# A change to a kernel

A Trainium2 kernel in raw Bass. Each change is traced through the code before it is run; then its result is given, and at the end why.

## The inputs

From the reference program:

~~~python
D_MODEL = 1024
BATCH = 1
SEQ = 256
DEPTH = 1
ATTN_HEADS = 8
ATTN_HEAD_DIM = 64
ATTN_WIDTH = ATTN_HEADS * ATTN_HEAD_DIM
MOBA_BLOCK = 256
MOBA_TOP_K = 3
Q_BLOCK = 128
MLSTM_HEADS = 4
MLSTM_HEAD_DIM = 128
MLSTM_WIDTH = MLSTM_HEADS * MLSTM_HEAD_DIM
MLSTM_CHUNK = 128
CONV_WIDTH = 4
FFN_HIDDEN = -(-8 * D_MODEL // (3 * 256)) * 256
NORM_EPS = 1e-6
IN_SPLITS = (ATTN_WIDTH, ATTN_WIDTH, ATTN_WIDTH,
             MLSTM_WIDTH, MLSTM_WIDTH, MLSTM_WIDTH, MLSTM_WIDTH,
             MLSTM_HEADS, MLSTM_HEADS, D_MODEL, D_MODEL)
IN_WIDTH = sum(IN_SPLITS)
kernel_name = 'hybrid_moba_mlstm_swiglu'
_drawn_inputs = setup_inputs
def setup_inputs(seed: int = 0) -> dict:
    key = jax.random.key(seed)
    ks = jax.random.split(key, 16)
    f32 = jnp.float32
    nrm = lambda k, shp: jax.random.normal(k, shp, f32)
    return {
        'x': nrm(ks[0], (BATCH, SEQ, D_MODEL)),
        'mix_norm_g': 1.0 + 0.02 * nrm(ks[1], (DEPTH, D_MODEL)),
        'w_in': nrm(ks[2], (DEPTH, D_MODEL, IN_WIDTH)) * D_MODEL ** -0.5,
        'conv_qk': nrm(ks[3], (DEPTH, CONV_WIDTH, 2 * MLSTM_WIDTH)) * CONV_WIDTH ** -0.5,
        'b_igate': 0.1 * nrm(ks[4], (DEPTH, MLSTM_HEADS)),
        'b_fgate': jnp.linspace(3.0, 6.0, MLSTM_HEADS, dtype=f32)[None, :] + 0.1 * nrm(ks[5], (DEPTH, MLSTM_HEADS)),
        'mlstm_norm_g': 1.0 + 0.02 * nrm(ks[6], (DEPTH, MLSTM_WIDTH)),
        'w_out_attn': nrm(ks[7], (DEPTH, ATTN_WIDTH, D_MODEL)) * ATTN_WIDTH ** -0.5,
        'w_out_mlstm': nrm(ks[8], (DEPTH, MLSTM_WIDTH, D_MODEL)) * MLSTM_WIDTH ** -0.5,
        'w_o': nrm(ks[9], (DEPTH, D_MODEL, D_MODEL)) * D_MODEL ** -0.5,
        'ffn_norm_g': 1.0 + 0.02 * nrm(ks[10], (DEPTH, D_MODEL)),
        'w_ffn_gate': nrm(ks[11], (DEPTH, D_MODEL, FFN_HIDDEN)) * D_MODEL ** -0.5,
        'w_ffn_up': nrm(ks[12], (DEPTH, D_MODEL, FFN_HIDDEN)) * D_MODEL ** -0.5,
        'w_ffn_down': nrm(ks[13], (DEPTH, FFN_HIDDEN, D_MODEL)) * FFN_HIDDEN ** -0.5,
        'final_norm_g': 1.0 + 0.02 * nrm(ks[14], (D_MODEL,)),
    }
def setup_inputs(seed=0):
    import zlib
    import numpy as np
    out = dict(_drawn_inputs(seed))
    spreads = {}
    factors = {'mix_norm_g': 2.738,
     'b_igate': 64.0,
     'mlstm_norm_g': 5.43,
     'ffn_norm_g': 4.402,
     'final_norm_g': 8.265}
    for name, (base, spread) in spreads.items():
        noise = np.random.default_rng([zlib.crc32(name.encode()), seed]).standard_normal(out[name].shape)
        drawn = base * np.exp(spread * noise) if base else spread * noise
        out[name] = jnp.asarray(drawn.astype(out[name].dtype))
    for name, factor in factors.items():
        out[name] = (out[name] * factor).astype(out[name].dtype)
    return out
~~~

## The kernel

This version passes the check below. Parts that the changes do not touch are left out, as marked.

~~~python
from contextlib import ExitStack
import concourse.bass as bass
from concourse import mybir
ALU = mybir.AluOpType
ACT = mybir.ActivationFunctionType
F32 = mybir.dt.float32
F32R = mybir.dt.float32r
BF16 = mybir.dt.bfloat16
P = 128
S = 256
T = S // P
D = 1024
KT = D // P
H_A, D_A = 8, 64
H_M, D_M = 4, 128
# ... lines 16 to 27 left out
CH = 2048
RAW = 3
RING = 6
BLOCKS = [Q_M, K_M, Q_A, K_A, V_A, V_M, O_M, G_A, G_A + 512, G_M, G_M + 512]
FEATURE_MAJOR = 4
GATES = 7
NB = len(BLOCKS)
C_OUT = 2 * NB
# ... lines 36 to 43 stand in the diff
WARM = 23
# ... lines 45 to 82 stand in the diff
    out_d = out[0].rearrange("(t p) n -> p t n", p=P)
    w_in_k = w_in[0].rearrange("(k p) n -> p k n", p=P)
    wo_k = w_o[0].rearrange("(k p) n -> p k n", p=P)
    woa_k = w_out_attn[0].rearrange("(k p) n -> p k n", p=P)
    wom_k = w_out_mlstm[0].rearrange("(k p) n -> p k n", p=P)
    gate_k = w_ffn_gate[0].rearrange("(k p) n -> p k n", p=P)
    up_k = w_ffn_up[0].rearrange("(k p) n -> p k n", p=P)
    down_k = w_ffn_down[0].rearrange("(k p) n -> p k n", p=P)
    with ExitStack() as ctx:
# ... lines 92 to 96 left out
        w_hi = sb("w_hi", [P, RING, CH], F32R)
        w_lo = sb("w_lo", [P, RING, CH], F32R)
        hT = sb("hT", [P, KT, 2, S], F32R)
        hT_hi, hT_lo = hT[:, :, 0, :], hT[:, :, 1, :]
        yT_hi = sb("yT_hi", [P, 8, S], F32R)
        yT_lo = sb("yT_lo", [P, 8, S], F32R)
        x_sb = sb("x_sb", [P, T * D])
        region_a = sb("region_a", [P, T * D])
        region_b = sb("region_b", [P, T * D])
# ... lines 106 to 115 left out
        hS = nc.alloc_sbuf_tensor_at("hS", [P, 2, 4, 512], F32R, offset=at_w_ml)
        assert nc.sbuf_base - at_w_ml == 2 * 4 * 512 * 4 and at_w_ml - at_v_att == CH * 4
        hid_n = sb("hid_n", [P, 512])
# ... lines 119 to 143 left out
        gate0, up0, gate1, up1 = (region_a[:, 512 * n:512 * (n + 1)] for n in range(4))
# ... lines 145 to 166 left out
        pa = ctx.enter_context(nc.psum_tensor("pa", [P, 4, 512], F32))
# ... lines 168 to 170 left out
        def pT_of(p):
            if p % 2 == 0:
                return pT
            return (region_a, region_b)[p // 2][:, 0:768].rearrange("p (e n) -> p e n", e=2)
# ... lines 175 to 177 left out
                return pa[:, 0:2, 2 * n:3 * n]
            return pa[:, (3, 0, 1)[h], 0:2 * n].rearrange("p (t n) -> p t n", t=T)
# ... lines 180 to 193 stand in the diff
        gain_loaded = sem("gain_loaded")
        gain_turned = sem("gain_turned")
# ... lines 196 to 206 left out
        chunk_loaded = [sem(f"chunk_loaded{s}") for s in range(RAW + 1)]
        hi_ready = sem("hi_ready")
        lo_ready = sem("lo_ready")
        chunk_used = sem("chunk_used")
# ... lines 211 to 226 left out
        normed = sem("normed")
# ... lines 228 to 287 left out
        plain_silu = sem("plain_silu")
        plain_prod = sem("plain_prod")
        plain_turned = sem("plain_turned")
        plain_hi_set = sem("plain_hi_set")
        plain_lo_set = sem("plain_lo_set")
        h_copied = sem("h_copied")
        h_summed = sem("h_summed")
        hS_hi_set = sem("hS_hi_set")
        hS_lo_set = sem("hS_lo_set")
        w_summed = sem("w_summed")
        part_kept = sem("part_kept")
        part_added = sem("part_added")
        set_silu = sem("set_silu")
        set_prod = sem("set_prod")
        set_turned = sem("set_turned")
        set_hi_set = sem("set_hi_set")
        set_lo_set = sem("set_lo_set")
# ... lines 305 to 316 left out
        def chunk_source(c):
            if c < C_OUT:
                b, h = divmod(c, 2)
# ... lines 320 to 322 left out
            if c < C_WO:
                m, n = divmod(c - C_OUT, 2)
                return (woa_k, wom_k)[m][:, :, 512 * n:512 * (n + 1)]
# ... lines 326 to 345 stand in the diff
        @block.sync
        def _(sp):
            def load(c, src):
                if c >= RAW:
                    sp.wait_ge(lo_ready, c - RAW + 1)
                if c == RAW:
                    sp.wait_ge(first_half_lo, 1)
                if c == 0:
                    sp.dma_start(as_source(w_raw[:, 0, 0:CH // 2], src), src[:, 0:2]).then_inc(first_half_loaded, 16)
                    sp.dma_start(as_source(w_raw[:, 0, CH // 2:CH], src), src[:, 2:4]).then_inc(chunk_loaded[0], 16)
                else:
                    sp.dma_start(as_source(w_raw[:, c % RAW, :], src), src).then_inc(chunk_loaded[c % RAW], 16)
            sp.dma_start(x_t[:, 0], x_d[:, 0]).then_inc(x_loaded[0], 16)
            sp.dma_start(x_t[:, 1], x_d[:, 1]).then_inc(x_loaded[1], 16)
            for c in range(C_FFN + 4):
                load(c, chunk_source(c))
                if c == 1:
                    with nc.allow_non_contiguous_dma(reason="four biases"):
                        sp.dma_start(b_if[:, 0:1], b_igate.rearrange("a h -> h a")).then_inc(bif_loaded, 16)
                        sp.dma_start(b_if[:, 1:2], b_fgate.rearrange("a h -> h a")).then_inc(bif_loaded, 16)
                    with nc.allow_non_contiguous_dma(reason="eight gate columns"):
                        sp.dma_start(wif_raw, w_in_k[:, :, I_M:I_M + 2 * H_M]).then_inc(wif_loaded, 16)
                if c == 25:
                    sp.wait_ge(prob_turned, H_A // 2)
                    sp.dma_start(x_sb[:, :].rearrange("p (t n) -> p t n", t=T), x_d).then_inc(x_reloaded, 16)
                    sp.wait_ge(pv_done, H_A // 2)
                    sp.dma_start(gain_ffn, ffn_norm_g[0:1, :].to_broadcast([P, D])).then_inc(gain_ffn_loaded, 16)
# ... lines 373 to 402 stand in the diff
            sp.wait_ge(stored, 16 * 4)
        @block.gpsimd
        def _(pool):
# ... lines 406 to 446 left out
            for lo in (0, 256):
                part = alibi[:, :, lo:lo + 128]
# ... lines 449 to 452 left out
            for lo in (0, 256):
                part = wm[:, :, lo:lo + 128]
# ... lines 455 to 474 left out
        def _(act):
# ... lines 476 to 523 left out
            def softmax_exp(p):
                act.wait_ge(nsmax_set, p + 1)
                for e in range(2):
                    for lo, hi, q in ((0, 128, 0), (128, 384, 1)):
                        n = 4 * p + 2 * e + q
                        part = prob[:, p % 2, e, lo:hi]
# ... lines 530 to 583 left out
            for c in range(C_OUT):
# ... lines 585 to 596 left out
                if c == 5:
# ... lines 598 to 608 left out
                    for n in range(4):
                        act.wait_ge(conv_step, 6 * (n + 1))
                        nc.scalar.activation(qk_m[:, 2 * n:2 * n + 2, :], qk_m[:, 2 * n:2 * n + 2, :],
                                             ACT.Silu).then_inc(silu_done, 1)
# ... lines 613 to 645 left out
                elif c == 7:
                    copy_rest(7)
                    act.wait_ge(exp_m_done, 1)
                    nc.scalar.activation(e_rows[0:H_M, :], row_e, ACT.Copy).then_inc(erow_hi_set, 1)
# ... lines 650 to 668 left out
            split_hi(C_FFN + 1)
# ... lines 670 to 672 left out
            split_hi(C_FFN + 2)
            turn_hi(6, 0, (pa[:, 0, :], pa[:, 1, :]))
            square(3, 0, x2_ready, 3)
            split_hi(C_FFN + 3)
            act.wait_ge(x2_ready, 4)
            act.wait_ge(sumsq_done, 3)
# ... lines 679 to 751 stand in the diff
                    act.wait_ge(x3_squares, n)
                nc.scalar.activation(o_sb[:, 0:cols.stop - cols.start], x_t[:, n // 2, cols], ACT.Square, scale=D ** -0.5,
                                     accum_out=sumsq[:, 8 + n:9 + n]).then_inc(x3_squares, 1)
            def out_scale(t, h, ready, gain_parts):
                act.wait_ge(gained[2 * t + h], gain_parts)
                act.wait_ge(rstd_done, 5 + t)
                nc.scalar.activation(rb_t[:, t, HALVES[h]], rb_t[:, t, HALVES[h]], ACT.Copy, scale=rstd[:, 4 + t:5 + t]
# ... lines 759 to 773 left out
        def _(dve):
# ... lines 775 to 779 left out
            def split_lo(c):
                dve.wait_ge(hi_ready, c + 1)
                nc.vector.tensor_tensor(w_lo[:, slot_of(c), :], w_raw[:, c % RAW, :],
                                        w_hi[:, slot_of(c), :].bitcast(F32), ALU.subtract).then_inc(lo_ready, 1)
            def turn_lo(e, t, banks):
                for b, bank in enumerate(banks):
                    dve.wait_ge(hT_hi_set, 2 * e + b + 1)
                    part = (slice(None), slice(4 * b, 4 * b + 4), slice(t * P, (t + 1) * P))
                    nc.vector.tensor_tensor(hT_lo[part], bank.rearrange("p (k n) -> p k n", k=4),
                                            hT_hi[part].bitcast(F32), ALU.subtract).then_inc(hT_lo_set, 1)
# ... lines 790 to 812 left out
            def score_w(h):
# ... lines 814 to 816 left out
                nc.vector.scalar_tensor_tensor(out=wm[:, h, :], in0=pa[:, h, 0:384], scalar=D_M ** -0.5,
                                               in1=wm[:, h, :], op0=ALU.mult, op1=ALU.mult).then_inc(w_ready, 1)
# ... lines 819 to 834 left out
            def prob_scale(p):
                dve.wait_ge(exp_done, p + 1)
                link(nc.vector.reciprocal(sinv[:, 4 * p:4 * p + 4], ssum[:, 4 * p:4 * p + 4]))
                for e in range(2):
                    for lo, hi, q in ((0, 128, 0), (128, 384, 1)):
                        n = 4 * p + 2 * e + q
                        part = prob[:, p % 2, e, lo:hi]
# ... lines 842 to 854 left out
            def head_out(h):
# ... lines 856 to 866 left out
                for t in range(T):
                    part = o_t[:, t, h * D_M:(h + 1) * D_M]
# ... lines 869 to 879 left out
            def merge(t, n):
# ... lines 881 to 887 left out
                part = (slice(None), t, slice(512 * n, 512 * (n + 1)))
# ... lines 889 to 962 left out
            for c in range(C_OUT):
# ... lines 964 to 1033 left out
                if c == 20:
                    dve.wait_ge(lnr_set, 1)
                    dve.wait_ge(var_set, H_M)
                    for h in range(H_M):
                        for t in range(T):
                            part = o_t[:, t, h * D_M:(h + 1) * D_M]
# ... lines 1040 to 1044 left out
                if c == 3:
                    dve.wait_ge(cols_turned, 1)
                    nc.vector.tensor_scalar(rcol[:, 0:8], pa[:, 0, 0:8], -1.0, None, ALU.mult).then_inc(rcol_set, 1)
# ... lines 1048 to 1086 left out
            residual(1, 0, pp[:, 2, :], chunk_used, C_WO + 3, x2_ready)
            residual(1, 1, pp[:, 3, :], chunk_used, C_WO + 4, x2_ready)
            dve.wait_ge(x2_ready, 4)
            dve.wait_ge(sumsq_done, 3)
            nc.vector.tensor_tensor_reduce(
                out=o_sb[:, 512:512 + D // 4], in0=x_t[:, 1, QUARTERS[3]], in1=x_t[:, 1, QUARTERS[3]], scale=1.0 / D,
                scalar=sumsq[:, 6:7], op0=ALU.mult, op1=ALU.add, accum_out=meansq[:, 3:4]).then_inc(x2_rest_square, 1)
            dve.wait_ge(x2_rest_square, 1)
            dve.wait_ge(sumsq_done, 4)
            nc.vector.scalar_tensor_tensor(out=meansq[:, 3:4], in0=sumsq[:, 7:8], scalar=EPS, in1=meansq[:, 3:4],
# ... lines 1097 to 1102 stand in the diff
            dve.wait_ge(h_summed, 1)
# ... lines 1104 to 1208 stand in the diff
            nc.vector.tensor_tensor(rb_t[:, 0, HALVES[0]], x_t[:, 0, HALVES[0]], gain_fin[:, HALVES[0]], ALU.mult
                                    ).then_inc(gained[0], 1)
# ... lines 1211 to 1214 left out
            nc.vector.tensor_tensor(rb_t[:, 0, HALVES[1]], x_t[:, 0, HALVES[1]], gain_fin[:, HALVES[1]], ALU.mult
# ... lines 1216 to 1218 left out
            last = (slice(None), 1, QUARTERS[3])
            dve.wait_ge(x3_part_done, 1)
            dve.wait_ge(ffn_out_done, 5)
            nc.vector.tensor_tensor(x_t[last], pa[:, 0, 0:D // 4], x_t[last], ALU.add).then_inc(x3_done[3], 1)
            dve.wait_ge(x3_done[3], 1)
            dve.wait_ge(x3_squares, 3)
            nc.vector.tensor_tensor_reduce(
                out=o_sb[:, 512:512 + D // 4], in0=x_t[last], in1=x_t[last], scale=1.0 / D, scalar=sumsq[:, 10:11],
                op0=ALU.mult, op1=ALU.add, accum_out=meansq[:, 5:6]).then_inc(x3_rest_square, 1)
# ... lines 1228 to 1239 left out
        def _(pe):
# ... lines 1241 to 1258 left out
            def token_product(o, aT_hi, aT_lo, k, t, w, s, start, stop):
                tok = slice(t * P, (t + 1) * P)
                mm(o, aT_hi[:, k, tok], w_hi[:, s, w], start=start, stop=False)
                mm(o, aT_lo[:, k, tok], w_hi[:, s, w], start=False, stop=False)
                return mm(o, aT_hi[:, k, tok], w_lo[:, s, w], start=False, stop=stop)
            def turn(src, banks, halves):
                for b, bank in enumerate(banks):
                    pe.wait_ge(normed, halves + b + 1)
# ... lines 1267 to 1347 left out
            def pv(p):
# ... lines 1349 to 1351 left out
                if p < 2:
                    first, second = (va_first[:, 2 * p + t, :] for t in range(T))
                else:
                    first, second = (pa[:, 2, (2 * (p - 2) + t) * P:(2 * (p - 2) + t + 1) * P] for t in range(T))
# ... lines 1356 to 1456 left out
            def turn_merged(t, banks):
                for n, bank in enumerate(banks):
                    pe.wait_ge(merged, 2 * t + n + 1)
                    for k in range(4):
                        part = ra_t[:, t, 512 * n + k * P:512 * n + (k + 1) * P]
                        ins = nc.tensor.transpose(bank[:, k * P:(k + 1) * P], part, ident[:, :])
                    ins.then_inc(turned, 1)
            for m, t in ((0, 0), (0, 1), (1, 0), (1, 1)):
# ... lines 1465 to 1473 left out
                for n in range(2):
                    c = C_OUT + 2 * m + n
                    pe.wait_ge(lo_ready, c + 1)
# ... lines 1477 to 1479 left out
                    ins.then_inc((mixed, chunk_used)[t], 1)
                    if m == 1 and t == 1 and n == 0:
                        turn_merged(0, (pa[:, 0, :], pa[:, 1, :]))
            for t in range(T):
                for h in range(2):
# ... lines 1485 to 1487 left out
                    for n in range(2):
# ... lines 1489 to 1491 left out
                        pe.wait_ge(lo_ready, c + 1)
                        for k in range(4):
                            ins = token_product((pa, pp)[t][:, 2 + n, :], hT_hi, hT_lo, 4 * h + k, t,
                                                slice(512 * k, 512 * (k + 1)), slot_of(c),
                                                h == 0 and k == 0, h == 1 and k == 3)
                        if t == 1:
# ... lines 1498 to 1514 stand in the diff
                    if n == 0 and t == 0 and k == 4:
                        turn(rb_t[:, 1], (pp[:, 0, :], pp[:, 1, :]), 2)
                if t == 1:
                    ins.then_inc(chunk_used, 2)
            def plain_turn(n):
                pe.wait_ge(plain_prod, n + 1)
                for f in range(2):
                    for t in range(T):
                        ins = nc.tensor.transpose(pa[:, 3, f * S + t * P:f * S + (t + 1) * P],
                                                  hid_n[:, t * 256 + f * P:t * 256 + (f + 1) * P], ident[:, :])
                ins.then_inc(plain_turned, 1)
            def set_turn(p):
                pe.wait_ge(set_prod, 2 * p + 2)
                for f in range(4):
                    for t, part in enumerate((gate0, gate1)):
# ... lines 1530 to 1546 stand in the diff
                for k in range(4):
                    w = slice(512 * k, 512 * (k + 1))
                    mm(o, a_hi[:, k, :], w_hi[:, s, w], start=(start and k == 0), stop=False, skip_group_check=True)
                    mm(o, a_lo[:, k, :], w_hi[:, s, w], start=False, stop=False, skip_group_check=True)
                    ins = mm(o, a_hi[:, k, :], w_lo[:, s, w], start=False, stop=(k == 3), skip_group_check=True)
                ins.then_inc(chunk_used, 1)
            def quarter(t, h):
# ... lines 1554 to 1611 stand in the diff
_INS = ['x', 'mix_norm_g', 'w_in', 'conv_qk', 'b_igate', 'b_fgate', 'mlstm_norm_g', 'w_out_attn',
        'w_out_mlstm', 'w_o', 'ffn_norm_g', 'w_ffn_gate', 'w_ffn_up', 'w_ffn_down', 'final_norm_g']
# ... lines 1614 to 1626 left out
~~~

## The check

Each version is built for the chip and then run in the instruction-level simulator with its race detector on. The run must end, and the outputs must be finite and agree with the reference within bounds. A version can fail by a data race, a semaphore race, a deadlock, NaN or inf, wrong values, a read of memory that it has not written, or a refusal by the build. The simulator fills memory that was never written with NaN and refuses most reads of bytes that still belong to an earlier tile.

## Change 1, to the kernel above

~~~diff
--- before.py
+++ after.py
@@ -36,8 +36,7 @@
 C_WO = C_OUT + 4
 C_FFN = C_WO + 4
 SETS = 3
-PLAIN = 2 + SETS
-FORMS = ("B11", "T1", "dA", "T2", "B22", "dB", "T3", "B21", "dN", "T4", "NG", "NU")
+PLAIN = 5
 SUMS = ("T1", "T2", "T3", "T4")
 QUARTERS = tuple(slice(D // 4 * n, D // 4 * (n + 1)) for n in range(4))
 HALVES = (slice(0, D // 2), slice(D // 2, D))
@@ -45,38 +44,65 @@
 AHEAD = 4
 def slot_of(c):
     return c % RING
-def forms_of(p):
-    if p == SETS:
-        return ("dA", "dB", "dN")
-    return tuple(n for n in FORMS if p or n != "dB")
 def places():
-    at, c = {}, C_FFN + 4
-    for p in range(SETS + 1):
-        for name in forms_of(p):
-            at[p, name] = c
-            c += 1
-    return at
+    names = [("NG", 0), ("NU", 0), ("NG", 1), ("NU", 1), ("dN", 0), ("NG", 2), ("NU", 2)]
+    for p in range(SETS):
+        names += [(n, p) for n in ("T1", "B11", "B22", "T2")] + [("dB", p - 1) if p else ("dN", 1)]
+        names += [("T3", p), ("B21", p)]
+        if p + 1 < SETS:
+            names += [("dN", p + 2), ("T4", p), ("NG", p + 3), ("NU", p + 3), ("dA", p)]
+        else:
+            names += [("T4", p), ("dN", p + 2), ("dA", p), ("dB", p)]
+    return {name: C_FFN + n for n, name in enumerate(names)}
+AT = places()
+C_SETS = C_FFN + 4
+def lo_place(name, p):
+    return 2 * AT[name, p]
+def sum_place(name, p):
+    return 2 * AT[name, p] - 3
+def sum_count(name, p):
+    return 4 * p + SUMS.index(name) + 1
+SUM_AHEAD = {AT[n, p] - 1: (n, p) for n, p in AT if n in SUMS}
+FORM = {c: form for form, c in AT.items()}
 def landings():
-    n = [(C_FFN + 4 - r + RAW - 1) // RAW for r in range(RAW)] + [0]
+    last = [max(c for c in range(C_SETS) if c % RAW == r) for r in range(RAW)]
+    free = [(2 * c, "lo", c + 1) for c in last] + [(2 * C_FFN + 3, "normed", 4)]
+    value = [c // RAW + 1 for c in last] + [0]
     where = {}
-    a, b, c, d = 1, 2, 3, 0
-    for p in range(SETS + 1):
-        for name, buf in (("B11", a), ("B12", b), ("B22", c), ("dA", d), ("dB", a), ("B21", d), ("dN", b),
-                          ("NG", a), ("NU", c)):
-            if p == SETS and name not in ("dA", "dB", "dN") or p == 0 and name == "dB":
-                continue
-            if p == SETS:
-                buf = {"dA": a, "dB": b, "dN": c}[name]
-            n[buf] += 1
-            where[p, name] = (buf, 16 * n[buf])
-        a, b, c, d = d, b, a, c
+    def place(name, p, *uses):
+        buf = min(range(RAW + 1), key=lambda n: free[n][0])
+        value[buf] += 1
+        where[name, p] = (buf, 16 * value[buf], *free[buf][1:])
+        free[buf] = max((sum_place(n, p), "sum", sum_count(n, p)) if n in SUMS and made else
+                        (lo_place(n, p), "lo", AT[n, p] + 1) for n, made in uses)
+    for c in range(C_SETS, C_FFN + len(AT)):
+        name, p = FORM[c]
+        if name == "T1":
+            place("B11", p, ("T1", True), ("B11", False))
+            place("B12", p, ("T3", True))
+            place("B22", p, ("T3", False))
+        elif name == "B21":
+            place(name, p, ("T4", True), (name, False))
+        elif name not in SUMS + ("B11", "B22"):
+            place(name, p, (name, False))
     return where
-AT = places()
 LANDED = landings()
+def split_behind(c):
+    name, p = FORM[c]
+    if (name, p) == ("dN", 0):
+        return [c + RING - 1, c + RING]
+    if name != "NU":
+        return [c + RING] if c + RING in FORM else []
+    first = AT["T1", 0]
+    if p == 0:
+        return [c + RING - 1]
+    if p == 1:
+        return [first, first + 1]
+    return [n for n in (c + RING - 1, c + RING) if n in FORM]
 def set_column(p):
-    return 512 + 768 * p
+    return 768 + 768 * p
 def plain_column(n):
-    return 256 * n if n < 2 else 1024 + 768 * (n - 2)
+    return 256 * n if n < 3 else 1280 + 768 * (n - 3)
 def build(nc, x, mix_norm_g, w_in, conv_qk, b_igate, b_fgate, mlstm_norm_g, w_out_attn,
           w_out_mlstm, w_o, ffn_norm_g, w_ffn_gate, w_ffn_up, w_ffn_down, final_norm_g, out):
     x_d = x[0].rearrange("(t p) n -> p t n", p=P)
@@ -180,14 +206,17 @@
         va_first = pa[:, :, 384:512]
         def raw_of(buf):
             return w_raw3[:, :] if buf == RAW else w_raw[:, buf, :]
-        def form_raw(p, name):
+        def form_raw(name, p):
             if name in ("T1", "T2", "T4"):
                 return region_b[:, :]
-            return raw_of(LANDED[p, "B22" if name == "T3" else name][0])
+            return raw_of(LANDED["B22" if name == "T3" else name, p][0])
         def plain_banks(n):
             return (pp if n == 1 else pa)[:, 2:4, :]
+        def plain_columns(n, name):
+            first = slot_of(AT["NG", n]) < slot_of(AT["NU", n])
+            return slice(0, 256) if first == (name == "NG") else slice(256, 512)
         def plain_yT(n):
-            return 0 if n == 0 else 4
+            return 4 + 2 * (n % 2)
         def conv_in(ft):
             return pp[:, ft, 0:S] if ft < 4 else k_in[:, ft - 4, :]
         x_loaded = [sem(f"x_loaded{t}") for t in range(T)]
@@ -326,20 +355,14 @@
             if c < C_FFN:
                 h, n = divmod(c - C_WO, 2)
                 return wo_k[:, 4 * h:4 * h + 4, 512 * n:512 * (n + 1)]
-            n, r = divmod(c - C_FFN, 2)
-            return (gate_k, up_k)[r][:, :, plain_column(n):plain_column(n) + 256]
-        def set_source(p, name):
+            return ffn_source(*FORM[c])
+        def ffn_source(name, p):
             if name in ("B11", "B12", "B21", "B22"):
                 half = slice(0, 4) if name in ("B11", "B12") else slice(4, 8)
                 return (gate_k if name in ("B11", "B21") else up_k)[:, half, set_column(p):set_column(p) + 512]
             if name in ("NG", "NU"):
-                return (gate_k if name == "NG" else up_k)[:, :, plain_column(p + 2):plain_column(p + 2) + 256]
-            if name == "dN":
-                row = plain_column(p + 1)
-            elif p == 0:
-                row = plain_column(0)
-            else:
-                row = set_column(p - 1) + (256 if name == "dB" else 0)
+                return (gate_k if name == "NG" else up_k)[:, :, plain_column(p):plain_column(p) + 256]
+            row = plain_column(p) if name == "dN" else set_column(p) + (256 if name == "dB" else 0)
             return down_k[:, row // P:row // P + 2, :]
         def as_source(ap, src):
             return ap.rearrange("p (k n) -> p k n", n=src.shape[-1])
@@ -373,30 +396,10 @@
                     sp.wait_ge(num_done, H_M)
                     sp.dma_start(gain_fin, final_norm_g.rearrange("(a n) -> a n", a=1).to_broadcast([P, D])
                                  ).then_inc(gain_fin_loaded, 16)
-            def load_form(p, name, done, value):
-                buf = LANDED[p, name][0]
-                src = set_source(p, name)
-                sp.wait_ge(done, value)
+            for (name, p), (buf, value, freed, count) in LANDED.items():
+                src = ffn_source(name, p)
+                sp.wait_ge({"lo": lo_ready, "sum": w_summed, "normed": normed}[freed], count)
                 sp.dma_start(as_source(raw_of(buf), src), src).then_inc(chunk_loaded[buf], 16)
-            for p in range(SETS):
-                if p == 0:
-                    load_form(p, "B11", lo_ready, C_FFN + 2)
-                    load_form(p, "B12", lo_ready, C_FFN + 3)
-                    load_form(p, "B22", normed, 4)
-                    load_form(p, "dA", lo_ready, C_FFN + 4)
-                else:
-                    load_form(p, "B11", w_summed, 4 * p)
-                    load_form(p, "B12", lo_ready, AT[p - 1, "dN"] + 1)
-                    load_form(p, "B22", lo_ready, AT[p - 1, "NG"] + 1)
-                    load_form(p, "dA", lo_ready, AT[p - 1, "NU"] + 1)
-                    load_form(p, "dB", lo_ready, AT[p, "B11"] + 1)
-                load_form(p, "B21", lo_ready, AT[p, "dA"] + 1)
-                load_form(p, "dN", w_summed, 4 * p + 3)
-                load_form(p, "NG", lo_ready, AT[p, "dB" if p else "B11"] + 1)
-                load_form(p, "NU", lo_ready, AT[p, "T3"] + 1)
-            load_form(SETS, "dA", w_summed, 4 * SETS)
-            load_form(SETS, "dB", lo_ready, AT[SETS - 1, "dN"] + 1)
-            load_form(SETS, "dN", lo_ready, AT[SETS - 1, "NG"] + 1)
             for ready, t, h in ((out00_ready, 0, 0), (out01_ready, 0, 1), (out11_ready, 1, 1)):
                 sp.wait_ge(ready, 1)
                 sp.dma_start(out_d[:, t, HALVES[h]], rb_t[:, t, HALVES[h]]).then_inc(stored, 16)
@@ -679,73 +682,71 @@
             nc.scalar.activation(o_sb[:, 0:D // 4], x_t[:, 1, QUARTERS[2]], ACT.Square, scale=D ** -0.5,
                                  accum_out=sumsq[:, 7:8]).then_inc(sumsq_done, 1)
             turn_hi(7, 1, (pp[:, 0, :], pp[:, 1, :]))
-            def form_hi(p, name):
-                c = AT[p, name]
+            def form_hi(c):
+                name, p = FORM[c]
                 if name in SUMS:
-                    act.wait_ge(w_summed, 4 * p + SUMS.index(name) + 1)
+                    act.wait_ge(w_summed, sum_count(name, p))
                 else:
-                    act.wait_ge(chunk_loaded[LANDED[p, name][0]], LANDED[p, name][1])
+                    act.wait_ge(chunk_loaded[LANDED[name, p][0]], LANDED[name, p][1])
                 act.wait_ge(chunk_used, c - RING + 1)
-                nc.scalar.activation(w_hi[:, slot_of(c), :], form_raw(p, name), ACT.Copy).then_inc(hi_ready, 1)
-            def plain_gate(n, used):
-                act.wait_ge(chunk_used, used)
-                nc.scalar.activation(hid_n[:, :].rearrange("p (t n) -> p t n", t=T), plain_banks(n)[:, :, 0:256],
-                                     ACT.Silu).then_inc(plain_silu, 1)
+                nc.scalar.activation(w_hi[:, slot_of(c), :], form_raw(name, p), ACT.Copy).then_inc(hi_ready, 1)
+            def plain_gate(n):
+                act.wait_ge(chunk_used, AT["NU", n] + 1)
+                nc.scalar.activation(hid_n[:, :].rearrange("p (t n) -> p t n", t=T),
+                                     plain_banks(n)[:, :, plain_columns(n, "NG")], ACT.Silu).then_inc(plain_silu, 1)
             def plain_hi(n):
                 act.wait_ge(plain_turned, n + 1)
                 f = plain_yT(n)
                 nc.scalar.activation(yT_hi[:, f:f + 2, :], pa[:, 3, :].rearrange("p (f n) -> p f n", f=2), ACT.Copy
                                      ).then_inc(plain_hi_set, 1)
-            def keep(part, bank, used):
-                act.wait_ge(chunk_used, used)
+            def keep(part, bank, name, p):
+                act.wait_ge(chunk_used, AT[name, p] + 1)
                 nc.scalar.activation(part, pa[:, bank, :], ACT.Copy).then_inc(part_kept, 1)
             nc.scalar.activation(sum4, pa[:, 0, :], ACT.Copy)
             act.wait_ge(hT_lo_set, 16)
             nc.scalar.activation(sum2, pp[:, 1, :], ACT.Copy).then_inc(h_copied, 1)
-            form_hi(0, "B11")
-            act.wait_ge(h_summed, 4)
-            nc.scalar.activation(hS[:, 0, :, :].rearrange("p f n -> p (f n)"), region_a[:, :], ACT.Copy
-                                 ).then_inc(hS_hi_set, 1)
-            plain_gate(0, C_FFN + 2)
-            form_hi(0, "T1")
-            plain_hi(0)
-            form_hi(0, "dA")
-            form_hi(0, "T2")
-            plain_gate(1, C_FFN + 4)
-            form_hi(0, "B22")
-            form_hi(0, "T3")
-            following = {c - RING: form for form, c in AT.items()}
-            for p in range(SETS):
-                for name in forms_of(p):
-                    c = AT[p, name]
-                    if name == "B11":
-                        if p == 0:
-                            act.wait_ge(hS_lo_set, 1)
-                        keep(gate0, 0, c + 1)
-                    elif name == "T1":
-                        keep(up1, 1, c + 1)
-                    elif name == "T2":
-                        keep(up0, 0, c + 1)
-                    elif name == "T3":
-                        plain_hi(p + 1)
-                    elif name == "T4":
-                        act.wait_ge(chunk_used, c + 1)
-                        nc.scalar.activation(gate1, pa[:, 0, :], ACT.Silu).then_inc(set_silu, 1)
-                    elif name == "NG":
-                        act.wait_ge(set_turned, p + 1)
+            form_hi(C_SETS)
+            form_hi(C_SETS + 1)
+            for c in range(C_FFN + 1, C_FFN + len(AT)):
+                name, p = FORM[c]
+                if name == "NG":
+                    continue
+                if name == "NU":
+                    if p == 1:
+                        plain_hi(0)
+                    elif p > 2:
+                        act.wait_ge(set_turned, p - 2)
                         nc.scalar.activation(yT_hi[:, 0:4, :],
                                              pa[:, 0:2, :].rearrange("p b (f n) -> p (b f) n", f=2), ACT.Copy
                                              ).then_inc(set_hi_set, 1)
-                    elif name == "NU":
-                        plain_gate(p + 2, c + 1)
-                        if c - 1 in following:
-                            form_hi(*following[c - 1])
-                    if name != "NG" and c in following:
-                        form_hi(*following[c])
-                    if name == "B21":
-                        act.wait_ge(part_added, 3 * p + 3)
-                        nc.scalar.activation(gate0, gate0, ACT.Silu).then_inc(set_silu, 1)
-            plain_hi(PLAIN - 1)
+                    plain_gate(p)
+                    if p == 0:
+                        act.wait_ge(h_summed, 4)
+                        nc.scalar.activation(hS[:, 0, :, :].rearrange("p f n -> p (f n)"), region_a[:, :], ACT.Copy
+                                             ).then_inc(hS_hi_set, 1)
+                elif name == "T1":
+                    if p == 0:
+                        act.wait_ge(hS_lo_set, 1)
+                    keep(up1, 1, name, p)
+                elif name == "B11":
+                    keep(gate0, 0, name, p)
+                elif name == "B22":
+                    plain_hi(p + 2)
+                elif name == "T2":
+                    keep(up0, 0, name, p)
+                elif name == "T4":
+                    act.wait_ge(chunk_used, c + 1)
+                    nc.scalar.activation(gate1, pa[:, 0, :], ACT.Silu).then_inc(set_silu, 1)
+                elif name == "dN" and p == 0:
+                    plain_hi(1)
+                for n in split_behind(c):
+                    form_hi(n)
+                if name == "B21":
+                    act.wait_ge(part_added, 3 * p + 3)
+                    nc.scalar.activation(gate0, gate0, ACT.Silu).then_inc(set_silu, 1)
+            act.wait_ge(set_turned, SETS)
+            nc.scalar.activation(yT_hi[:, 0:4, :], pa[:, 0:2, :].rearrange("p b (f n) -> p (b f) n", f=2), ACT.Copy
+                                 ).then_inc(set_hi_set, 1)
             def out_square(n, ready, cols):
                 act.wait_ge(ready, 1)
                 if n:
@@ -1097,6 +1098,7 @@
                                            op0=ALU.add, op1=ALU.add).then_inc(x2_meansq_set, 1)
             norm(3, gain_ffn)
             turn_lo(7, 1, (pp[:, 0, :], pp[:, 1, :]))
+            split_lo(C_FFN + 3)
             dve.wait_ge(h_copied, 1)
             nc.vector.tensor_tensor(sum1, pp[:, 0, :], sum2, ALU.add).then_inc(h_summed, 1)
             nc.vector.tensor_tensor(sum3, sum4, pp[:, 0, :], ALU.subtract).then_inc(h_summed, 1)
@@ -1104,105 +1106,82 @@
             nc.vector.tensor_tensor(sum2, sum1, sum4, ALU.subtract).then_inc(h_summed, 1)
             dve.wait_ge(h_summed, 3)
             nc.vector.tensor_tensor(sum4, pa[:, 1, :], sum2, ALU.subtract).then_inc(h_summed, 1)
-            split_lo(C_FFN + 3)
-            def form_lo(p, name):
-                c = AT[p, name]
-                dve.wait_ge(hi_ready, c + 1)
-                nc.vector.tensor_tensor(w_lo[:, slot_of(c), :], form_raw(p, name),
-                                        w_hi[:, slot_of(c), :].bitcast(F32), ALU.subtract).then_inc(lo_ready, 1)
-            def form_sum(p, name):
+            def form_sum(name, p):
                 first, second = {"T1": ("B12", "B11"), "T2": ("B22", "T1"), "T3": ("B22", "B12"),
                                  "T4": ("B21", "T2")}[name]
-                dve.wait_ge(chunk_loaded[LANDED[p, first][0]], LANDED[p, first][1])
+                dve.wait_ge(chunk_loaded[LANDED[first, p][0]], LANDED[first, p][1])
                 if name == "T1":
-                    dve.wait_ge(chunk_loaded[LANDED[p, "B11"][0]], LANDED[p, "B11"][1])
+                    dve.wait_ge(chunk_loaded[LANDED[second, p][0]], LANDED[second, p][1])
                     if p:
-                        dve.wait_ge(lo_ready, AT[p - 1, "T4"] + 1)
-                elif name == "T2":
-                    dve.wait_ge(w_summed, 4 * p + 1)
-                    dve.wait_ge(lo_ready, AT[p, "T1"] + 1)
+                        dve.wait_ge(lo_ready, AT["T4", p - 1] + 1)
                 elif name == "T3":
-                    dve.wait_ge(lo_ready, AT[p, "B22"] + 1)
+                    dve.wait_ge(lo_ready, AT["B22", p] + 1)
+                    dve.wait_ge(w_summed, sum_count("T2", p))
                 else:
-                    dve.wait_ge(w_summed, 4 * p + 2)
-                    dve.wait_ge(lo_ready, AT[p, "T2"] + 1)
-                with_ = region_b[:, :] if second in SUMS else raw_of(LANDED[p, second][0])
-                nc.vector.tensor_tensor(form_raw(p, name), raw_of(LANDED[p, first][0]), with_, ALU.subtract
+                    dve.wait_ge(w_summed, sum_count(second, p))
+                    dve.wait_ge(lo_ready, AT[second, p] + 1)
+                with_ = region_b[:, :] if second in SUMS else raw_of(LANDED[second, p][0])
+                nc.vector.tensor_tensor(form_raw(name, p), raw_of(LANDED[first, p][0]), with_, ALU.subtract
                                         ).then_inc(w_summed, 1)
+            def form_lo(c):
+                if c in SUM_AHEAD:
+                    form_sum(*SUM_AHEAD[c])
+                dve.wait_ge(hi_ready, c + 1)
+                nc.vector.tensor_tensor(w_lo[:, slot_of(c), :], form_raw(*FORM[c]),
+                                        w_hi[:, slot_of(c), :].bitcast(F32), ALU.subtract).then_inc(lo_ready, 1)
             def plain_product(n):
                 dve.wait_ge(plain_silu, n + 1)
                 hid = hid_n[:, :].rearrange("p (t n) -> p t n", t=T)
-                nc.vector.tensor_tensor(hid, plain_banks(n)[:, :, 256:512], hid, ALU.mult).then_inc(plain_prod, 1)
+                nc.vector.tensor_tensor(hid, plain_banks(n)[:, :, plain_columns(n, "NU")], hid, ALU.mult).then_inc(plain_prod, 1)
             def plain_lo(n):
                 dve.wait_ge(plain_hi_set, n + 1)
                 f = plain_yT(n)
                 nc.vector.tensor_tensor(yT_lo[:, f:f + 2, :], pa[:, 3, :].rearrange("p (f n) -> p f n", f=2),
                                         yT_hi[:, f:f + 2, :].bitcast(F32), ALU.subtract).then_inc(plain_lo_set, 1)
-            def add_part(part, bank, used, kept):
-                dve.wait_ge(chunk_used, used)
+            def set_lo(p):
+                dve.wait_ge(set_hi_set, p + 1)
+                nc.vector.tensor_tensor(yT_lo[:, 0:4, :], pa[:, 0:2, :].rearrange("p b (f n) -> p (b f) n", f=2),
+                                        yT_hi[:, 0:4, :].bitcast(F32), ALU.subtract).then_inc(set_lo_set, 1)
+            def add_part(part, bank, c, kept):
+                dve.wait_ge(chunk_used, c + 1)
                 dve.wait_ge(part_kept, kept)
                 nc.vector.tensor_tensor(part, pa[:, bank, :], part, ALU.add).then_inc(part_added, 1)
-            form_sum(0, "T1")
-            form_lo(0, "B11")
-            plain_product(0)
-            form_lo(0, "T1")
-            plain_lo(0)
-            dve.wait_ge(hS_hi_set, 1)
-            nc.vector.tensor_tensor(hS[:, 1, :, :].rearrange("p f n -> p (f n)"), region_a[:, :],
-                                    hS[:, 0, :, :].rearrange("p f n -> p (f n)").bitcast(F32), ALU.subtract
-                                    ).then_inc(hS_lo_set, 1)
-            form_sum(0, "T2")
-            form_lo(0, "dA")
-            plain_product(1)
-            form_lo(0, "T2")
-            form_lo(0, "B22")
-            form_sum(0, "T3")
-            form_lo(0, "T3")
-            following = {c - RING: form for form, c in AT.items()}
-            def next_lo(c):
-                if c not in following:
-                    return
-                p, name = following[c]
-                form_lo(p, name)
-                if name == "T1":
-                    form_sum(p, "T2")
+            form_lo(C_SETS)
+            form_lo(C_SETS + 1)
+            for c in range(C_FFN + 1, C_FFN + len(AT)):
+                name, p = FORM[c]
+                if name == "NG":
+                    continue
+                if name == "NU":
+                    if p == 1:
+                        plain_lo(0)
+                    elif p > 2:
+                        set_lo(p - 3)
+                    plain_product(p)
+                    if p == 0:
+                        dve.wait_ge(hS_hi_set, 1)
+                        nc.vector.tensor_tensor(hS[:, 1, :, :].rearrange("p f n -> p (f n)"), region_a[:, :],
+                                                hS[:, 0, :, :].rearrange("p f n -> p (f n)").bitcast(F32),
+                                                ALU.subtract).then_inc(hS_lo_set, 1)
+                elif name == "dN" and p == 0:
+                    plain_lo(1)
                 elif name == "B22":
-                    form_sum(p, "T3")
+                    plain_lo(p + 2)
+                elif name == "T3":
+                    add_part(up0, 1, AT["B22", p], 3 * p + 3)
+                    add_part(up1, 0, c, 3 * p + 1)
                 elif name == "B21":
-                    form_sum(p, "T4")
-            for p in range(SETS):
-                for name in forms_of(p):
-                    c = AT[p, name]
-                    if name == "B22":
-                        add_part(up0, 1, c + 1, 3 * p + 3)
-                        if p == 0:
-                            form_sum(1, "T1")
-                    elif name == "dB" and p + 1 < SETS:
-                        form_sum(p + 1, "T1")
-                    elif name == "T3":
-                        plain_lo(p + 1)
-                        add_part(up1, 0, c + 1, 3 * p + 2)
-                    elif name == "B21":
-                        add_part(gate0, 1, c + 1, 3 * p + 1)
-                    elif name == "dN":
-                        dve.wait_ge(set_silu, 2 * p + 1)
-                        dve.wait_ge(part_added, 3 * p + 1)
-                        nc.vector.tensor_tensor(gate0, gate0, up0, ALU.mult).then_inc(set_prod, 1)
-                    elif name == "T4":
-                        dve.wait_ge(set_silu, 2 * p + 2)
-                        dve.wait_ge(part_added, 3 * p + 2)
-                        nc.vector.tensor_tensor(gate1, gate1, up1, ALU.mult).then_inc(set_prod, 1)
-                    elif name == "NG":
-                        dve.wait_ge(set_hi_set, p + 1)
-                        nc.vector.tensor_tensor(yT_lo[:, 0:4, :],
-                                                pa[:, 0:2, :].rearrange("p b (f n) -> p (b f) n", f=2),
-                                                yT_hi[:, 0:4, :].bitcast(F32), ALU.subtract).then_inc(set_lo_set, 1)
-                    elif name == "NU":
-                        plain_product(p + 2)
-                        next_lo(c - 1)
-                    if name != "NG":
-                        next_lo(c)
-            plain_lo(PLAIN - 1)
+                    add_part(gate0, 2, c, 3 * p + 2)
+                elif name == "T4":
+                    dve.wait_ge(set_silu, 2 * p + 1)
+                    dve.wait_ge(part_added, 3 * p + 1)
+                    nc.vector.tensor_tensor(gate0, gate0, up0, ALU.mult).then_inc(set_prod, 1)
+                    dve.wait_ge(set_silu, 2 * p + 2)
+                    dve.wait_ge(part_added, 3 * p + 2)
+                    nc.vector.tensor_tensor(gate1, gate1, up1, ALU.mult).then_inc(set_prod, 1)
+                for n in split_behind(c):
+                    form_lo(n)
+            set_lo(SETS - 1)
             dve.wait_ge(gain_fin_loaded, 16)
             residual(0, 0, pp[:, 0, :], ffn_out_done, 1, x3_done[0])
             dve.wait_ge(x3_done[0], 1)
@@ -1498,17 +1477,20 @@
                             ins.then_inc(chunk_used, 1)
                         elif h == 1:
                             ins.then_inc(wo_half, 1)
-            def plain(n, c, t):
+            def plain(n, t):
                 tok = slice(t * P, (t + 1) * P)
-                s = slot_of(c)
+                c = AT["NG", n]
+                low, high = sorted((slot_of(c), slot_of(c + 1)))
                 if n == 0:
                     pe.wait_ge(hT_lo_set, 14 + 2 * t)
-                elif n > 2:
+                elif t == 0 and n > 2:
+                    pe.wait_ge(part_added, 3 * (n - 2))
+                elif t == 1 and n > 1:
                     pe.wait_ge(plain_lo_set, n)
                 pe.wait_ge(lo_ready, c + 2)
                 o = plain_banks(n)[:, t, :]
                 for k in range(KT):
-                    w = (slice(None), slice(s, s + 2), slice(256 * k, 256 * (k + 1)))
+                    w = (slice(None), slice(low, high + 1, high - low), slice(256 * k, 256 * (k + 1)))
                     mm(o, hT_hi[:, k, tok], w_hi[w], start=(k == 0), stop=False)
                     mm(o, hT_lo[:, k, tok], w_hi[w], start=False, stop=False)
                     ins = mm(o, hT_hi[:, k, tok], w_lo[w], start=False, stop=(k == KT - 1))
@@ -1530,17 +1512,28 @@
                         ins = nc.tensor.transpose(pa[:, f // 2, (f % 2) * S + t * P:(f % 2) * S + (t + 1) * P],
                                                   part[:, f * P:(f + 1) * P], ident[:, :])
                 ins.then_inc(set_turned, 1)
-            def down(c, y, start=False):
+            def down(name, p, tiles=(0, 1)):
+                c = AT[name, p]
+                y = {"dA": 0, "dB": 2, "dN": plain_yT(p)}[name]
+                if name == "dN":
+                    pe.wait_ge(plain_lo_set, p + 1)
+                    if p == 0:
+                        pe.wait_ge(h_summed, 4)
+                else:
+                    pe.wait_ge(set_lo_set, p + 1)
                 pe.wait_ge(lo_ready, c + 1)
-                for t in range(T):
+                for t in tiles:
+                    if name == "dN" and p == 0 and t == 1:
+                        pe.wait_ge(plain_prod, 2)
                     for k in range(2):
                         for n in range(2):
                             ins = token_product(pp[:, 2 * t + n, :], yT_hi, yT_lo, y + k, t,
                                                 slice(1024 * k + 512 * n, 1024 * k + 512 * (n + 1)), slot_of(c),
-                                                start and k == 0, False)
-                ins.then_inc(chunk_used, 1)
-            def product(p, name, bank, a_hi, a_lo, start):
-                c = AT[p, name]
+                                                name == "dN" and p == 0 and k == 0, False)
+                if 1 in tiles:
+                    ins.then_inc(chunk_used, 1)
+            def product(name, p, bank, a_hi, a_lo, start):
+                c = AT[name, p]
                 s = slot_of(c)
                 pe.wait_ge(lo_ready, c + 1)
                 o = pa[:, bank, :]
@@ -1554,58 +1547,57 @@
                 return tuple(part[:, 4 * h:4 * h + 4, t * P:(t + 1) * P] for part in (hT_hi, hT_lo))
             def summed(n):
                 return tuple(hS[:, r, n, :].rearrange("p (k n) -> p k n", k=4) for r in range(2))
-            plain(0, C_FFN, 0)
-            plain(0, C_FFN, 1)
-            plain(1, C_FFN + 2, 0)
+            plain(0, 0)
+            plain(0, 1)
+            plain(1, 0)
             plain_turn(0)
-            plain(1, C_FFN + 2, 1)
+            plain(1, 1)
+            down("dN", 0)
+            plain_turn(1)
+            plain(2, 0)
+            plain(2, 1)
             for p in range(SETS):
-                if p == 0:
-                    pe.wait_ge(h_summed, 4)
-                else:
-                    pe.wait_ge(set_lo_set, p)
-                product(p, "B11", 0, *quarter(0, 0), True)
                 if p == 0:
                     pe.wait_ge(hS_lo_set, 1)
                 else:
-                    pe.wait_ge(part_added, 3 * p)
-                product(p, "T1", 1, *summed(0), True)
+                    pe.wait_ge(set_lo_set, p)
+                product("T1", p, 1, *summed(0), True)
+                product("B11", p, 0, *quarter(0, 0), True)
+                plain_turn(p + 2)
+                pe.wait_ge(part_kept, 3 * p + 1)
+                product("B22", p, 1, *summed(2), False)
+                pe.wait_ge(part_kept, 3 * p + 2)
+                product("T2", p, 0, *summed(1), False)
                 if p == 0:
-                    pe.wait_ge(plain_lo_set, 1)
-                    pe.wait_ge(plain_prod, 2)
-                down(AT[p, "dA"], 0, p == 0)
-                pe.wait_ge(part_kept, 3 * p + 1)
-                product(p, "T2", 0, *summed(1), False)
-                pe.wait_ge(part_kept, 3 * p + 2)
-                product(p, "B22", 1, *summed(2), False)
-                if p:
-                    down(AT[p, "dB"], 2)
+                    down("dN", 1)
+                else:
+                    down("dB", p - 1)
                 pe.wait_ge(part_kept, 3 * p + 3)
-                product(p, "T3", 0, *summed(3), False)
-                plain_turn(p + 1)
-                pe.wait_ge(part_added, 3 * p + 1)
-                product(p, "B21", 1, *quarter(0, 1), True)
-                pe.wait_ge(plain_lo_set, p + 2)
-                down(AT[p, "dN"], 4)
+                product("T3", p, 0, *summed(3), False)
+                product("B21", p, 2, *quarter(0, 1), True)
+                if p + 1 < SETS:
+                    down("dN", p + 2)
                 pe.wait_ge(part_added, 3 * p + 2)
-                product(p, "T4", 0, *quarter(1, 1), False)
-                plain(p + 2, AT[p, "NG"], 0)
-                set_turn(p)
-                plain(p + 2, AT[p, "NG"], 1)
-            pe.wait_ge(set_lo_set, SETS)
-            down(AT[SETS, "dA"], 0)
-            plain_turn(PLAIN - 1)
-            down(AT[SETS, "dB"], 2)
-            c = AT[SETS, "dN"]
+                product("T4", p, 0, *quarter(1, 1), False)
+                if p + 1 < SETS:
+                    plain(p + 3, 0)
+                    set_turn(p)
+                    plain(p + 3, 1)
+                    down("dA", p)
+                else:
+                    down("dN", p + 2, (0,))
+                    set_turn(p)
+                    down("dN", p + 2, (1,))
+                    down("dA", p)
+            c = AT["dB", SETS - 1]
             pe.wait_ge(lo_ready, c + 1)
-            pe.wait_ge(plain_lo_set, PLAIN)
             for t in range(T):
                 for o, start, cols in ((pp[:, 2 * t, :], False, HALVES[0]), (pp[:, 2 * t + 1, :], False, HALVES[1])
                                        ) if t == 0 else (
                         (pp[:, 2, :], False, HALVES[0]), (pp[:, 3, 0:256], False, QUARTERS[2]),
                         (pa[:, 0, 0:256], True, QUARTERS[3])):
                     for k in range(2):
-                        ins = token_product(o, yT_hi, yT_lo, 4 + k, t,
+                        ins = token_product(o, yT_hi, yT_lo, 2 + k, t,
                                             slice(1024 * k + cols.start, 1024 * k + cols.stop), slot_of(c),
                                             start and k == 0, k == 1)
                     ins.then_inc(ffn_out_done, 1)
~~~

### Trace

1. Hunks in order.
 - Constants: FORMS goes; the plain count stays 5.
 - `places()`, `landings()` and the column maps are rewritten, and `split_behind`, which orders the splits, is new; `places()` and `landings()` fix slots, raw buffers and load waits.
 - `form_raw`, `plain_columns` and `plain_yT` are new or changed (yT 4..7 for plain tiles).
 - `chunk_source` goes through `FORM`; one SP loop over `LANDED` replaces `load_form`.
 - ACT: new loop over c, keeps reordered (up1, gate0, up0).
 - DVE: `split_lo(C_FFN + 3)` moved up, sums issued by `SUM_AHEAD`, gate0 partial read from bank 2.
 - PE: strided `plain`, `down` with tiles, dN0 starts the pp sums, B21 into bank 2, final product is dB of set 2.

2. Places, with C_FFN = 22+4+4 = 30. NG0 30, NU0 31, NG1 32, NU1 33, dN0 34, NG2 35, NU2 36. Set 0: T1 37, B11 38, B22 39, T2 40, dN1 41, T3 42, B21 43, dN2 44, T4 45, NG3 46, NU3 47, dA0 48. Set 1: T1 49, B11 50, B22 51, T2 52, dB0 53, T3 54, B21 55, dN3 56, T4 57, NG4 58, NU4 59, dA1 60. Set 2: T1 61, B11 62, B22 63, T2 64, dB1 65, T3 66, B21 67, T4 68, dN4 69, dA2 70, dB2 71. PE issues exactly this order.

3. Coverage of the 2816 hidden columns. Plain: 0, 256, 512, 1280, 2048, each 256 wide. Sets: 768, 1536, 2304, each 512 wide. Together 0..2816 without overlap. The down rows use the same columns, 11 blocks in all.

4. Does the split order skip a chunk? ACT and DVE first do 34, 35. Then c=31 gives 36; 33 gives 37, 38; 34 gives 39, 40; 36 gives 41, 42; 37..45 give 43..51; 47 gives 52, 53; 48..57 give 54..63; 59 gives 64, 65; 60..65 give 66..71. Every chunk appears once, in order, so `hi_ready` and `lo_ready` counts match c+1. Each hi waits `chunk_used, c - RING + 1`; chunk 40 at c=34 needs 35, which dN0 supplies before `plain_turn(1)`.

5. Raw buffers. Initial frees: buf1 lo 32, buf3 normed 4, buf2 lo 33, buf0 lo 34; landed counts 12, 11, 11, 0 match the loads of chunks 0..33.
 - dN0 buf1, NG2 buf3, NU2 buf2, B11 buf0, B12 buf1 (lo 35), B22 buf3 (lo 36), dN1 buf2 (lo 37), B21 buf0 (lo 39), dN2 buf1 (sum 3), NG3 buf2 (lo 42), NU3 buf3 (lo 43), dA0 buf0 (sum 4).
 - Set 1: B11 buf1 (lo 45), B12 buf2 (lo 47), B22 buf3 (lo 48), dB0 buf0 (lo 49), B21 buf1 (lo 51), dN3 buf2 (sum 7), NG4 buf0 (lo 54), NU4 buf3 (lo 55), dA1 buf1 (sum 8).
 - Set 2: B11 buf2 (lo 57), B12 buf0 (lo 59), B22 buf3 (lo 60), dB1 buf1 (lo 61), B21 buf2 (lo 63), dN4 buf0 (sum 11), dA2 buf1 (lo 66), dB2 buf3 (lo 67).

6. Can SP's in-order waits block a sum? T1 of set 0 runs before lo(36) and needs B12, gated on lo 35, which is met. T1 of set 1 runs before lo(48); B12 needs 47, met. T1 of set 2 runs before lo(60); B12 needs 59, met. T4 of set 2 runs before lo(67); B21 needs lo 63, met. Apart from `normed` 4, which is set after lo 33, the frees ascend in time, and no cycle appears.

7. Is dA0's overwrite of buf0 on `w_summed` 4 ordered after lo(43), which also reads B21? T4's own waits reach only `lo_ready` 41. Both readers are VectorE instructions, lo(43) directly before the sum on that queue. The Trainium skill's VectorE page says the next op does not start until the 8-stage pipe empties, and all of lo(43)'s inputs have been consumed by then. Its warning concerns fresh data read by a following op; here the hazard is a later overwrite, and the T4 sum's completion stands between. B11's sum read is covered too: hi(37) waits `w_summed` 1 and lo(37) waits that hi.

8. region_b and T3. T2 overwrites T1 after `lo_ready, 38`, and T4 overwrites T2 after 41. T1 of set 1 waits 46, the lo of T4. T3 overwrites B22's buffer after lo 40 and `w_summed` 2, so both other readers are done. Each lo implies its hi.

9. NG2 sits in slot 5 and NU2 in slot 0. `slice(0, 6, 5)` takes 0 then 5, so NU lands in columns 0:256. `plain_columns(2, "NG")` evaluates 5 < 0, False, giving 256:512, and NU gets 0:256. The later pairs are slots 4, 5. The stride is 10240 elements, within the 16-bit step.

10. Banks 2 and 3. `plain(2, 0)` writes bank 2 with no wait of its own; `plain_turn(0)` had waited `plain_prod` 1, after plain 0's last reader. `plain(2, 1)` waits `plain_lo_set` 2, the last read of bank 3. B21 writes bank 2 after `plain_turn(p+2)` waited `plain_prod` p+3. `plain(3, 0)` waits `part_added` 3 and `plain(4, 0)` waits 6; gate0's add is now third in each set, so the counts are right. `plain_turn(1)` waits `plain_prod` 2, issued on DVE after `plain_lo(0)`, and dN0 waited `plain_lo_set` 1.

11. Banks 0 and 1. T1 starts bank 1, kept as 3p+1; B11 starts bank 0, kept as 3p+2; B22 waits 3p+1, T2 waits 3p+2, and T3 waits 3p+3. The DVE adds use up0 3p+3, up1 3p+1, gate0 3p+2, matching the keep order. T4 waits `part_added` 3p+2, after the up1 read of bank 0. `set_turn` waits `set_prod` 2p+2, after every read of both banks. The next T1 waits `set_lo_set`.

12. pp sums. dN0 has `start` at k=0 for each bank; t=0 follows `h_summed` 4, after sum reads of pp 0 and 1; t=1 follows `plain_prod` 2, after reads of pp 2 and 3. No later down starts again. For dN4 only the second call increments `chunk_used`, once.

13. hid_n and yT. Gate(1) follows `plain_hi(0)`, gate(2) follows `plain_hi(1)`, gate(3) `plain_hi(2)`, gate(4) `plain_hi(3)`, each waiting on the turn that read hid_n. yT 4:6 is rewritten for plain 2 after dN0, since PE issues dN0 before that turn; plain 3 follows dN1, plain 4 follows dN2. yT 0:4 is rewritten for set 1 after dB0 and for set 2 after dB1.

14. Tail. The last product waits `lo_ready` 72 and reads yT 2, 3; dA2 before it waited `set_lo_set` 3. That wait also frees bank 0 for `start=True`. DVE's later write of rb_t follows `ffn_out_done`, hence lo 72. region_a: ACT's first keep waits `hS_lo_set` 1, and T1 on PE does too.

15. Could the engines block one another at set 0's end? ACT at c=43 needs `chunk_used` 44 (B21) and `part_added` 3; DVE's adds need T3, B21 and ACT's earlier keeps (`part_kept` up to 3). PE's dN2 needs lo 45, done at c=38; T4 needs lo 46, done at c=39. Nothing closes a loop.

16. Weighing. No fault was found. The riskiest new access is the load into a raw buffer chosen by `landings()`, above all dA0 over B21; step 7 closes it by queue order and the T4 sum's `w_summed` increment. The layouts under `w_raw3` are not printed, but its load still waits `normed` 4. The forecast is a pass.

Verdict before the run: it passes the check (chance of passing: 87 in 100).

### Result

The version passed the check. It also gave the right result on a Trainium2 chip.

## Why change 1 passed

A near version deadlocked:

~~~text
DeadlockException: Deadlock detected!
simulate(): machine quiescent with 14 timeline(s) still parked — deadlock:
  Core 0: DVE is stuck at I-1373 (TensorTensor, kernel.py:1118): hi_ready (Sem119) is 71 and must be >= 72. Everything found on this core that adds to it has run; DVE I-779 (TensorCopy, kernel.py:926) is the last in program order.
  Core 0: PL is stuck at I-258 (TensorTensor, kernel.py:457): x3_meansq_set0 (Sem228) is 0 and must be >= 1. ACT I-731 (Activation, kernel.py:753) would add 1, but comes 7 instructions after I-719, where ACT is stuck.
[cut]
~~~

From that version to this one (the hunks that bear on the fault; 6 others are left out):

~~~diff
--- before.py
+++ after.py
@@ -88,4 +88,16 @@
     return where
 LANDED = landings()
+def split_behind(c):
+    name, p = FORM[c]
+    if (name, p) == ("dN", 0):
+        return [c + RING - 1, c + RING]
+    if name != "NU":
+        return [c + RING] if c + RING in FORM else []
+    first = AT["T1", 0]
+    if p == 0:
+        return [c + RING - 1]
+    if p == 1:
+        return [first, first + 1]
+    return [n for n in (c + RING - 1, c + RING) if n in FORM]
 def set_column(p):
     return 768 + 768 * p
@@ -695,7 +707,5 @@
             nc.scalar.activation(sum2, pp[:, 1, :], ACT.Copy).then_inc(h_copied, 1)
             form_hi(C_SETS)
-            act.wait_ge(h_summed, 4)
-            nc.scalar.activation(hS[:, 0, :, :].rearrange("p f n -> p (f n)"), region_a[:, :], ACT.Copy
-                                 ).then_inc(hS_hi_set, 1)
+            form_hi(C_SETS + 1)
             for c in range(C_FFN + 1, C_FFN + len(AT)):
                 name, p = FORM[c]
@@ -711,6 +721,8 @@
                                              ).then_inc(set_hi_set, 1)
                     plain_gate(p)
-                    if c + RING - 1 in FORM:
-                        form_hi(c + RING - 1)
+                    if p == 0:
+                        act.wait_ge(h_summed, 4)
+                        nc.scalar.activation(hS[:, 0, :, :].rearrange("p f n -> p (f n)"), region_a[:, :], ACT.Copy
+                                             ).then_inc(hS_hi_set, 1)
                 elif name == "T1":
                     if p == 0:
@@ -728,6 +740,6 @@
                 elif name == "dN" and p == 0:
                     plain_hi(1)
-                if c + RING in FORM:
-                    form_hi(c + RING)
+                for n in split_behind(c):
+                    form_hi(n)
                 if name == "B21":
                     act.wait_ge(part_added, 3 * p + 3)
@@ -1136,8 +1148,5 @@
                 nc.vector.tensor_tensor(part, pa[:, bank, :], part, ALU.add).then_inc(part_added, 1)
             form_lo(C_SETS)
-            dve.wait_ge(hS_hi_set, 1)
-            nc.vector.tensor_tensor(hS[:, 1, :, :].rearrange("p f n -> p (f n)"), region_a[:, :],
-                                    hS[:, 0, :, :].rearrange("p f n -> p (f n)").bitcast(F32), ALU.subtract
-                                    ).then_inc(hS_lo_set, 1)
+            form_lo(C_SETS + 1)
             for c in range(C_FFN + 1, C_FFN + len(AT)):
                 name, p = FORM[c]
@@ -1150,6 +1159,9 @@
                         set_lo(p - 3)
                     plain_product(p)
-                    if c + RING - 1 in FORM:
-                        form_lo(c + RING - 1)
+                    if p == 0:
+                        dve.wait_ge(hS_hi_set, 1)
+                        nc.vector.tensor_tensor(hS[:, 1, :, :].rearrange("p f n -> p (f n)"), region_a[:, :],
+                                                hS[:, 0, :, :].rearrange("p f n -> p (f n)").bitcast(F32),
+                                                ALU.subtract).then_inc(hS_lo_set, 1)
                 elif name == "dN" and p == 0:
                     plain_lo(1)
@@ -1168,6 +1180,6 @@
                     dve.wait_ge(part_added, 3 * p + 2)
                     nc.vector.tensor_tensor(gate1, gate1, up1, ALU.mult).then_inc(set_prod, 1)
-                if c + RING in FORM:
-                    form_lo(c + RING)
+                for n in split_behind(c):
+                    form_lo(n)
             set_lo(SETS - 1)
             dve.wait_ge(gain_fin_loaded, 16)
~~~

The change could most easily break in the order of weight splits. `hi_ready` and `lo_ready` are bare counts, and in the FFN part the readers of a split chunk c wait for at least c+1, so ACT and DVE must split each chunk once, in order. The chunks are 0 to 71.

The passing version runs `form_hi(C_SETS)` and `form_hi(C_SETS + 1)` (34, 35) before the loop. `split_behind` then gives 36 at c=31, 37 and 38 at c=33, 39 and 40 at c=34, 41 and 42 at c=36, and so on to 71. DVE calls `form_lo` in the same order.

The near version had only `form_hi(C_SETS)` before the loop. At c=31 it ran `form_hi(c + RING - 1)` and `form_hi(c + RING)`, which are 36 and 37. Chunk 35, NG of plain tile 2, was never split. The rest, up to 71, came once each, so `hi_ready` ended at 71. DVE had the same gap, and `form_lo(71)` waits `dve.wait_ge(hi_ready, c + 1)`, which is 72. The message says exactly that: 71, must be >= 72, and every instruction that adds has run. Pool, waiting on `x3_meansq_set0`, is downstream. The skipped split also leaves slot 5 without NG2, so values would be wrong too (not run). The deciding rule comes from the code, and the message confirms it.

The trace in hindsight. The forecast was right. Step 4 decided it: it lists 34, 35, then 36 through 71 and finds each chunk once, which is the property the near version lacked. Its numbers and those of the buffer table in step 5 recount correctly.

Step 10 is false in "with no wait of its own": `plain(2, 0)` waits `lo_ready` 37. It only lacks a separate wait for the bank.

Step 7 leaves out the VectorE page's caveat that a next op that is not held starts earlier. The order it needs rests on the strict FIFO queue and the sum's completion.

Step 14 rests on left-out lines for what `rb_t` overlays. The pass settles, for the simulator, the doubts about load order and blocking in steps 6 and 15.

To carry over. When a pipeline's prologue and its look-ahead loop share one counting semaphore, list the indices both produce, in order, and check that none is missing at the seam; a single skipped item may only show as a deadlock at the last one.
